# A change to a kernel

A Trainium2 kernel in raw Bass. Each change is traced through the code before it is run; then its result is given, and at the end why.

## The inputs

From the reference program:

~~~python
D_MODEL = 2048
BATCH = 1
SEQ = 512
DEPTH = 1
CTX_LEN = 256
GRID_W = 64
W_CONV = 1024
CONV_K = 3
SSM_H = 16
SSM_P = 64
W_SSM = 1024
SSM_G = W_SSM // SSM_H
W_FFT = 1024
FFT_GROUPS = 4
FFT_GW = W_FFT // FFT_GROUPS
N_BRANCH = 3
RMS_EPS = 1e-6
U_OFF = 4 * W_CONV
IN_WIDTH = 4 * W_CONV + 2 * W_SSM + 2 * W_FFT + N_BRANCH * D_MODEL
kernel_name = "hybrid_conv_s5_fnet_parallel_dit_block"
_drawn_inputs = setup_inputs
def setup_inputs(seed: int = 0) -> dict:
    key = jax.random.key(seed)
    ks = jax.random.split(key, 26)
    f32 = jnp.float32
    nrm = lambda k, shape, std: jax.random.normal(k, shape, f32) * std
    inp = {}
    inp['x'] = nrm(ks[0], (BATCH, SEQ, D_MODEL), 1.0)
    inp['c'] = nrm(ks[1], (BATCH, D_MODEL), 1.0)
    inp['ctx'] = nrm(ks[2], (BATCH, CTX_LEN, D_MODEL), 1.0)
    inp['c_ctx'] = nrm(ks[3], (D_MODEL,), 1.0)
    inp['w_ada'] = nrm(ks[4], (DEPTH, D_MODEL, 3 * D_MODEL), 0.5 * D_MODEL ** -0.5)
    inp['b_ada'] = nrm(ks[5], (DEPTH, 3 * D_MODEL), 0.01)
    inp['g_pre'] = 1.0 + nrm(ks[6], (DEPTH, D_MODEL), 0.02)
    inp['g_post'] = 1.0 + nrm(ks[7], (DEPTH, D_MODEL), 0.02)
    inp['w_in'] = nrm(ks[8], (DEPTH, D_MODEL, IN_WIDTH), D_MODEL ** -0.5)
    inp['conv_w'] = nrm(ks[9], (DEPTH, CONV_K, W_CONV), CONV_K ** -0.5)
    inp['ssm_lam_re'] = -0.5 + nrm(ks[10], (DEPTH, 2, SSM_G, SSM_P), 0.01)
    inp['ssm_lam_im'] = (math.pi * jnp.arange(SSM_P, dtype=f32)
                         + nrm(ks[11], (DEPTH, 2, SSM_G, SSM_P), 0.01))
    inp['ssm_log_dt'] = jax.random.uniform(ks[12], (DEPTH, 2, SSM_G), f32,
                                           minval=math.log(1e-3), maxval=math.log(1e-1))
    inp['ssm_b_re'] = nrm(ks[13], (DEPTH, 2, SSM_G, SSM_P, SSM_H), (2 * SSM_H) ** -0.5)
    inp['ssm_b_im'] = nrm(ks[14], (DEPTH, 2, SSM_G, SSM_P, SSM_H), (2 * SSM_H) ** -0.5)
    inp['ssm_c_re'] = nrm(ks[15], (DEPTH, 2, SSM_G, SSM_H, SSM_P), SSM_P ** -0.5)
    inp['ssm_c_im'] = nrm(ks[16], (DEPTH, 2, SSM_G, SSM_H, SSM_P), SSM_P ** -0.5)
    inp['ssm_d'] = nrm(ks[17], (DEPTH, W_SSM), 1.0)
    inp['glu_wa'] = nrm(ks[18], (DEPTH, W_SSM, W_SSM), W_SSM ** -0.5)
    inp['glu_wb'] = nrm(ks[19], (DEPTH, W_SSM, W_SSM), W_SSM ** -0.5)
    inp['fourier_w'] = nrm(ks[20], (DEPTH, W_FFT, W_FFT), W_FFT ** -0.5)
    inp['proj_a'] = nrm(ks[21], (DEPTH, W_CONV, D_MODEL), W_CONV ** -0.5)
    inp['proj_b'] = nrm(ks[22], (DEPTH, W_SSM, D_MODEL), W_SSM ** -0.5)
    inp['proj_c'] = nrm(ks[23], (DEPTH, W_FFT, D_MODEL), W_FFT ** -0.5)
    inp['w_out'] = nrm(ks[24], (DEPTH, D_MODEL, D_MODEL), D_MODEL ** -0.5)
    return inp
def setup_inputs(seed=0):
    import zlib
    import numpy as np
    out = dict(_drawn_inputs(seed))
    spreads = {}
    factors = {'ctx': 64.0,
     'c_ctx': 64.0,
     'b_ada': 4.727,
     'g_pre': 5.057,
     'g_post': 67.201,
     'ssm_lam_re': 64.0,
     'ssm_lam_im': 37.824,
     'ssm_log_dt': 44.936,
     'ssm_b_re': 55.168,
     'ssm_b_im': 54.864,
     'ssm_c_re': 54.632,
     'ssm_c_im': 52.896,
     'ssm_d': 4.103,
     'glu_wa': 3.598,
     'glu_wb': 5.848,
     'proj_b': 3.57,
     'fourier_w': 2.997,
     'proj_c': 2.998}
    for name, (base, spread) in spreads.items():
        noise = np.random.default_rng([zlib.crc32(name.encode()), seed]).standard_normal(out[name].shape)
        drawn = base * np.exp(spread * noise) if base else spread * noise
        out[name] = __import__('jax').numpy.asarray(drawn.astype(out[name].dtype))
    for name, factor in factors.items():
        out[name] = (out[name] * factor).astype(out[name].dtype)
    return out
~~~

## The kernel

This version passes the check below. Parts that the changes do not touch are left out, as marked.

~~~python
import math
import numpy as np
import concourse.bass as bass
from concourse import mybir
F32 = mybir.dt.float32
F32R = mybir.dt.float32r
I32 = mybir.dt.int32
ALU = mybir.AluOpType
ACT = mybir.ActivationFunctionType
D = 2048
T = 512
TC = 256
GRID = 64
W = 1024
H, P, G = 16, 64, 64
# ... lines 16 to 19 left out
L = 8
NC, NX = TC // L, T // L
NQ = NC + NX
TU = TC + T
GB = 128 // H
NB = G // GB
PB = GB // 2
COL = dict(xa=0, ba=W, ca=2 * W, za=3 * W, u=4 * W, zb=5 * W, f=6 * W, zc=7 * W, gl=8 * W)
NSLOT = 4
TAB = 2 * (L + 1) * 2 * GB + 2 * 2 * GB * H
GC = 256
UNIT = 8
V_BADA, V_GPRE, V_CONV, V_C, V_CC, V_END = 0, 32, 48, 72, 88, 104
class Count:
    def __init__(self, eng, sem):
        self.eng, self.sem, self.n, self.added = eng, sem, 0, 0
    def add(self, ins):
        ins.then_inc(self.sem, 1)
# ... lines 38 to 40 left out
    def wait(self, n=None):
        self.eng.wait_ge(self.sem, self.n if n is None else n)
# ... lines 43 to 59 stand in the diff
            b_re, b_im, c_re, c_im, ssm_d, glu_wa, glu_wb, fourier_w, proj_a, proj_b, proj_c, w_out,
            dft_w, dft_t, out):
# ... lines 62 to 66 left out
    def at(name, shape, off, dt=F32):
        n = int(np.prod(shape[1:])) * 4
        assert off + n <= top, (name, off, n, top)
        return nc.alloc_sbuf_tensor_at(name, shape, dt, offset=off)
# ... lines 71 to 73 left out
        def __call__(self, name, shape, dt=F32):
# ... lines 75 to 79 left out
    ident = keep("ident", [128, 128])
# ... lines 81 to 85 left out
    dtab = keep("dtab", [128, G])
    wslot_at = keep.p
    wslot = keep("wslot", [128, NSLOT, UNIT * 128])
    hx_at = keep.p
    wlo = at("wlo", [128, NSLOT, UNIT * 128], wslot_at, F32R)
# ... lines 91 to 93 left out
    whi = keep("whi", [128, 2, UNIT * 128], F32R)
# ... lines 95 to 99 left out
    PWr = r("PWr", [128, 7, 64])
    PWi = r("PWi", [128, 7, 64])
    R8 = r("R8", [128, 64])
    tab_at = r.p
    tab = r("tab", [128, TAB])
# ... lines 105 to 111 stand in the diff
    Cp = r("Cp", [128, 2, GB, (L + 1) * H])
    VT = r("VT", [128, 2, GB, 128])
    Z = at("Z", [128, 2, 2, PB, NQ], r.p - 2 * GB * 128 * 4)
    M = r("M", [128, GB, 128])
    Tl = r("Tl", [16, GB, 15 * H])
    U = r("U", [128, GB, NQ])
    S = r("S", [128, 2, 2, PB, NQ])
    PH = r("PH", [128, 2, 2, PB, NQ])
# ... lines 120 to 130 stand in the diff
    hcl_at = r.p
    hcl = r("hcl", [128, KD, TC], F32R)
# ... lines 133 to 194 left out
    y_dram = nc.dram_tensor("y_dram", (128, NB * T), F32, kind="Internal").ap()
    ss = nc.alloc_psum_tensor("ss", [128, 4, 512], F32)
    ac = nc.alloc_psum_tensor("ac", [128, 4, 512], F32)
    sem = nc.alloc_semaphore
    ada_in, u_out, gw_in = ([sem(f"{name}{i}") for i in range(n)]
                            for name, n in (("ada_in", 4), ("u_out", 2), ("gw_in", 4)))
    w_in_s = [sem(f"w_in{i}") for i in range(NSLOT)]
    ac_free = [sem(f"ac_free{i}") for i in range(4)]
    dve_s, act_s, pool_s = (sem(name) for name in ("dve_steps", "act_steps", "pool_steps"))
    vec_in, x_in, ssm_in, b_in, ada_used, w_used, id_done, vec_ps, vec_cp = map(
        sem, "vec_in x_in ssm_in b_in ada_used w_used id_done vec_ps vec_cp".split())
    sg_done, cs_done, row_cp, col_ps, col_cp, zn_done, p0_ps, p0_cp, brw_done = map(
        sem, "sg_done cs_done row_cp col_ps col_cp zn_done p0_ps p0_cp brw_done".split())
    pw_tab, bb_done, var_done, rt_done, rs_done, y_done, h_ps, h_done, ac_done = map(
# ... lines 209 to 218 stand in the diff
        sem, "ml_done o_free gate_used gate_out a_done m_done ge_in ge_th gl_sig".split())
    gl_done, pw_done, p_cp, p_ps, dft_in, zc_sig, gb_ps, gg_done, gp_in = map(
        sem, "gl_done pw_done p_cp p_ps dft_in zc_sig gb_ps gg_done gp_in".split())
    sq_done, o_done, xr_in, out_s, gpr_ps = map(
        sem, "sq_done o_done xr_in out_s gpr_ps".split())
# ... lines 224 to 235 left out
    U0, A0 = [0], [0]
# ... lines 237 to 244 left out
    def unit(k, i, j):
        per = len(stream[k][1](0)) if k < 8 else 8
        return i * per + (U0[k] + j), (U0[k] + j) % NSLOT, \
            i * (per * 16 // NSLOT) + ((U0[k] + j) // NSLOT + 1) * 16
# ... lines 249 to 251 left out
    def _(sp):
        for rr, src in ((V_BADA, b_ada[0:1, 0:2 * D]), (V_GPRE, g_pre[0:1, :]), (V_CONV, conv_w),
                        (V_C, c[0:1, :]), (V_CC, c_ctx.rearrange("(a n) -> a n", a=1))):
# ... lines 255 to 267 left out
        for i, src in enumerate((lam_re, lam_im)):
            sp.dma_start(lam[:, i, :], src[0].rearrange("d g p -> (d g) p")).then_inc(ssm_in, 16)
# ... lines 270 to 278 left out
        for n in range(4, 32):
            ada_unit(n)
            if n in EXTRAS:
                dst, src, done = others.pop(0)
                sp.dma_start(dst, src).then_inc(done, 16)
        assert not others
        def gate_loads(br, i, j):
            if j == 0 and (br or not isinstance(i, int)):
                col = i * GC + (br * 4 - 1) * GC
                if not isinstance(col, int):
                    sp.compute_val(col * 4)
                sp.wait_ge(gate_used, i * KD + br * 4 * KD)
                sp.dma_start(gate_dram[:, bass.ds(i * GC + (br * 4 - 1) * GC, GC)], gacc[:, :]).then_inc(gate_out, 16)
# ... lines 292 to 299 stand in the diff
                    sp.compute_val((i * GC + (2 * D + br * 4 * GC)) * 4)
                if br or not isinstance(i, int) or r > 3:
# ... lines 302 to 305 left out
        def u_store(i, j):
            if not isinstance(i, int):
                sp.compute_val((i * 2 + j) * (TU * 4))
            sp.wait_ge(ac_free[2 * j], i + 1)
            sp.dma_start(u_dram[:, bass.ds((i * 2 + j) * TU, TU)], uS[:, j, :]).then_inc(u_out[j], 16)
# ... lines 311 to 316 stand in the diff
            for l in range(L):
# ... lines 318 to 334 stand in the diff
        for src in (Ar[:, :, :], Ai[:, :, :]):
            for e in range(L + 1):
                sp.dma_start(tab_dram.rearrange("p (b n) -> p b n", n=TAB)[:, :, at_:at_ + 16],
                             src[:, e, :].rearrange("p (b n) -> p b n", n=16)).then_inc(tab_out, 16)
                at_ += 16
        for src in (B1, C1):
            sp.dma_start(tab_dram.rearrange("p (b n) -> p b n", n=TAB)[:, :, at_:at_ + 256],
                         src[:, :, :].rearrange("p (b c) h -> p b (c h)", c=16)).then_inc(tab_out, 16)
            at_ += 256
# ... lines 344 to 351 stand in the diff
                    cc = (ii * m + jj) * 128 + col
                    if not isinstance(cc, int):
                        sp.compute_val(cc * 4)
                    if not isinstance(u, int) or u >= NSLOT:
                        sp.wait_ge(w_used, u - (NSLOT - 1))
                    cc = (ii * m + jj) * 128 + col
                    sp.dma_start(wslot[:, s, :].rearrange("p (k c) -> p k c", k=UNIT),
                                 mat[row:row + 1024, bass.ds(cc, 128)]
                                 .rearrange("(k p) c -> p k c", p=128)).then_inc(w_in_s[s], 16)
                    if k == 0 and j % 2 and not (isinstance(i, int) and i == 0):
                        u_store(i - 1, j // 2)
                    if k == 1 and j == 1 and isinstance(i, int) and i == 0:
                        u_store(KW // 2 - 1, 0)
                        u_store(KW // 2 - 1, 1)
                        sp.wait_ge(tab_out, 16 * TAB_STORES)
                        for q in range(2):
                            sp.wait_ge(u_out[q], 8 * NB)
                        sp.wait_ge(w_used, U0[1])
                        tab_load(0)
# ... lines 371 to 383 stand in the diff
                sp.dma_start(fw_dram[r0 + 129:r0 + FGW, :].rearrange("r (a c) -> a r c", a=2),
                             fourier_w[r0 + 129:r0 + FGW, :].rearrange("r (a c) -> a r c", a=2)[:, ::-1, :])\
                    .then_inc(fw_out, 16)
            if k == 5:
                sp.wait_ge(fw_out, 32 * FG)
                sp.wait_ge(w_used, U0[5])
                sp.dma_start(dftw[:, :, :], dft_w.rearrange("(k p) c -> p k c", p=128)).then_inc(dft_in, 16)
                sp.dma_start(dftt[:, :, :, :], dft_t.rearrange("a (k p) c -> p a k c", p=128)).then_inc(dft_in, 16)
        for cb in range(4):
            for j in range(8):
                u = U0[-1] + cb * 8 + j
                sp.wait_ge(w_used, u - (NSLOT - 1))
# ... lines 396 to 398 left out
                if cb == 0 and j == 3:
                    sp.wait_ge(w_used, U0[-1])
# ... lines 401 to 413 left out
    def _(pool):
        st = Count(pool, pool_s)
# ... lines 416 to 424 left out
        def lo(k, i, j):
            u, s, _ = unit(k, i, j)
# ... lines 427 to 467 stand in the diff
        pe.wait_ge(id_done, 1)
        pe.wait_ge(vec_in, 96)
        tr(ss[:, 0, 0:V_END], vrow[:, :], ident[0:V_END, 0:V_END])
        tr(ss[:, 1, 0:G], drow[:, :, :].rearrange("n l h -> n (l h)"), ident[0:G, 0:G]).then_inc(vec_ps, 1)
# ... lines 472 to 512 left out
        for k in range(KD):
# ... lines 514 to 518 left out
            for t in range(CT):
                last = tr(ss[:, b + 1, t * 128:(t + 1) * 128], cn[:, t, k * 128:(k + 1) * 128], ident[:, :])
            last.then_inc(h_ps, 1)
# ... lines 522 to 528 stand in the diff
                pe.wait_ge(ac_free[bank], i * (ACCS[k] // 4) + ((A0[k] + a) // 4 + mix))
            for v in range(nu):
                u, s, arrived = unit(k, i, j + v)
                h = (U0[k] + j + v) % 2
                pe.wait_ge(w_hi, u + 1)
                for q in range(UNIT):
                    w = whi[:, h, q * 128:(q + 1) * 128]
                    xh, xl = rhs(v * UNIT + q)
                    mm(ac[:, bank, :], w, xh, start=(v == 0 and q == 0), stop=False)
                    mm(ac[:, bank, :], w, xl, start=False, stop=False)
                pe.wait_ge(w_lo, u + 1)
                for q in range(UNIT):
# ... lines 541 to 546 stand in the diff
                    n = i * 4 + a
                    if a >= 4 or not isinstance(n, int) or n >= 4:
                        pe.wait_ge(ac_free[a], i)
                for v in range(2):
                    u, s, _ = unit(0, i, 2 * j + v)
                    pe.wait_ge(w_hi, u + 1)
                    for q in range(UNIT):
                        n = v * UNIT + q
                        if isinstance(i, int) and i == 0 and j == 0:
                            pe.wait_ge(h_done, n + 1)
                            pe.wait_ge(hc_done, n + 1)
# ... lines 558 to 563 left out
                    pe.wait_ge(w_lo, u + 1)
                    for q in range(UNIT):
                        n = v * UNIT + q
                        w = wlo[:, s, q * 128:(q + 1) * 128]
                        f = dict(start=False, stop=(n == KD - 1))
                        mm(ac[:, 2 * j, :], w, hxh[:, n, :], **f)
# ... lines 570 to 581 stand in the diff
            product(1, b, 2, 2, 1, xs_of)
            pe.wait_ge(u_in, b * (16 * L) + 16 * L)
            for d in range(2):
                pe.wait_ge(vt_cp, 2 * b + 1 + d)
                for g in range(GB):
                    last = mm(ss[:, 2 * d + g // 4, (g % 4) * NQ:(g % 4 + 1) * NQ], VT[:, d, g, :], U[:, g, :],
                              start=True, stop=True)
                last.then_inc(s_ps, 1)
# ... lines 590 to 600 stand in the diff
            pe.wait_ge(t_add, b + 1)
# ... lines 602 to 613 stand in the diff
                    product(k, i, 3 * j, 2, 2 * j, xs_of)
                    if j == 0:
                        pe.wait_ge(*ready)
                    product(k, i, 3 * j + 2, 1, 2 * j + 1, ba_of)
# ... lines 618 to 668 left out
        for cb in range(4):
# ... lines 670 to 672 left out
            for j in range(8):
                u, s, _ = unit(8, cb, j)
# ... lines 675 to 705 left out
    def _(act):
        st = Count(act, act_s)
        a = nc.scalar.activation
        cp = lambda o, i, scale=1.0: nc.scalar.activation(o, i, ACT.Copy, scale=scale)
# ... lines 710 to 725 left out
        for h in range(H):
            for ri in range(2):
                pr = slice(64 * ri, 64 * ri + 64)
# ... lines 729 to 742 left out
        def hi(k, i, j):
            u, s, arrived = unit(k, i, j)
            if k or j > 1 or not isinstance(i, int) or i:
                act.wait_ge(w_used, u - 1)
            act.wait_ge(w_in_s[s], arrived)
            cp(whi[:, (U0[k] + j) % 2, :], wslot[:, s, :]).then_inc(w_hi, 1)
        for k in range(KD):
            act.wait_ge(ht_done, k + 1)
            cp(hxh[:, k, :], htmp[:, k % 3, 0:T])
            cp(hch[:, k, :], htmp[:, k % 3, T:TU]).then_inc(hh_done, 1)
# ... lines 753 to 755 left out
        def u_turn(i):
            for j in range(2):
                hi(0, i, 2 * j + 2)
                hi(0, i, 2 * j + 3)
                act.wait_ge(w_used, i * 4 + (2 * j + 2))
# ... lines 761 to 763 left out
                o = uS[:, j, :].rearrange("p (l c) -> p l c", c=NQ)
                cp(o[:, :, 0:NC], places(ac[:, 2 * j + 1, 0:TC])).then_inc(ac_free[2 * j + 1], 1)
# ... lines 766 to 783 stand in the diff
            if not first:
                act.wait_ge(x_done, b)
# ... lines 786 to 789 left out
                last.then_inc(vt_cp, 1)
            hi(1, b, 4)
# ... lines 792 to 808 stand in the diff
            act.wait_ge(k_ps, b + 1)
# ... lines 810 to 817 stand in the diff
            act.wait_ge(t_add, b + 1)
            if not first:
                act.wait_ge(y_ps, b)
# ... lines 821 to 833 stand in the diff
            if n >= 4:
                act.wait_ge(hl_done, n - 3)
            cp(hit[:, n % 4, :], Abr[:, sl(n, T)]).then_inc(hit_done, 1)
        act.wait_ge(hl_done, KW)
        def merge(k):
            def body(i):
                for j in range(4):
                    hi(k, i, 3 * j + 2)
                    hi(k, i, 3 * j + 3)
                    act.wait_ge(w_used, i * 12 + (U0[k] + 3 * j + 2))
                    if j:
                        freed(act, k, i, 2 * j - 1)
                    elif not isinstance(i, int) or i:
                        freed(act, k, i - 1, 7)
                    a(gsig[:, :], ac[:, (2 * j) % 4, :], ACT.Sigmoid).then_inc(ac_free[(2 * j) % 4], 1)
                    hi(k, i, 3 * j + 4)
                    if k == 2 and j % 2:
                        act.wait_ge(ge_in, i * 2 + (j + 1) // 2)
                        a(gtm1[:, :], gtm1[:, :], ACT.Tanh, scale=math.sqrt(2.0 / math.pi)).then_inc(ge_th, 1)
# ... lines 853 to 927 left out
    def _(dve):
        st = Count(dve, dve_s)
        v = nc.vector
        tt, ts_, stt, cpy = v.tensor_tensor, v.tensor_scalar, v.scalar_tensor_tensor, v.tensor_copy
        link = st.link
# ... lines 933 to 1007 left out
        for _ in range(3):
# ... lines 1009 to 1022 left out
        for n, dst in ((4, PWr[:, 0, :]), (5, PWi[:, 0, :]), (6, R8[:, :])):
            for s in range(2):
                pr = slice(64 * s, 64 * s + 64)
# ... lines 1026 to 1031 left out
        for n0, m in ((1, 1), (2, 2), (4, 4)):
# ... lines 1033 to 1035 left out
            ta = tq[:, 0:8 * m, :].rearrange("p (m a) h -> p m (a h)", m=m)
            tb = tq[:, 32:32 + 8 * m, :].rearrange("p (m a) h -> p m (a h)", m=m)
# ... lines 1038 to 1043 left out
        for n in range(6):
            re, im = PWr[:, n, :], PWi[:, n, :]
# ... lines 1046 to 1077 left out
        def context_lo(k):
            dve.wait_ge(hh_done, k + 1)
            tt(hcl[:, k, :], htmp[:, k % 3, T:TU], hch[:, k, :].bitcast(F32), ALU.subtract).then_inc(hc_done, 1)
        for k in range(KD):
# ... lines 1082 to 1084 left out
            if k >= 3:
                dve.wait_ge(h_done, k - 2)
                dve.wait_ge(hc_done, k - 2)
# ... lines 1088 to 1093 left out
        def powers(dst, A, e0, n, rev, b, d, T1, T2, tmp):
            shape = [128, GB, n, H]
# ... lines 1096 to 1099 left out
            if rev:
                o, tmp = o[:, :, ::-1, :], tmp[:, :, ::-1, :]
# ... lines 1102 to 1152 stand in the diff
            tt(zi, pr, si, ALU.mult)
            tt(t1[:, 0:n], pi, si, ALU.mult)
# ... lines 1155 to 1160 stand in the diff
                        q = Z[:, ri, d, l, :]
                        rr = R8[:, bass.ds(b * 8 + d * 4 + l, 1)]
# ... lines 1163 to 1173 stand in the diff
                tt(oa3, P_(0), S_(ri), ALU.mult)
                last = tt(ob3, P_(1), S_(1 - ri), ALU.mult)
            link(last)
            for ri in range(2):
                op = ALU.subtract if ri == 0 else ALU.add
                for s in range(2):
                    for d in range(2):
                        oa, ob = (t1[64 * s:64 * s + 64, (2 * ri + k) * 512 + d * 256:(2 * ri + k) * 512 + d * 256 + 256]
                                  .rearrange("p (l c) -> p l c", l=PB) for k in range(2))
# ... lines 1183 to 1193 stand in the diff
            tt(sg[:, :], sg[:, :], ac[:, 3, :], ALU.mult).then_inc(ac_free[3], 1)
# ... lines 1195 to 1227 stand in the diff
            if r == 0:
                if br or not isinstance(i, int):
# ... lines 1230 to 1235 left out
        def split(hi, lo, src=gt[:, :]):
            link(cpy(hi, src))
            return tt(lo, src, hi.bitcast(F32), ALU.subtract)
        by_place = lambda q: q.rearrange("p (c l) -> p l c", l=L)
        def gelu_in(b):
            dve.wait_ge(y_in, 16)
# ... lines 1242 to 1253 left out
        def merge(k, br):
            def body(i):
                for j in range(4):
                    o = mT[:, bass.ds(i * (4 * T) + j * T, T)]
                    lo(k, i, 3 * j + 2)
                    if br < 2:
                        for r in (0, 1):
                            gate_tile(br, i, 4 * j + r)
                    lo(k, i, 3 * j + 3)
                    if br < 2:
                        for r in (2, 3):
                            gate_tile(br, i, 4 * j + r)
                    freed(dve, k, i, 2 * j)
                    dve.wait_ge(w_used, i * 12 + (U0[k] + 3 * j + 3))
                    free = ac_free[(2 * j + 1) % 4]
                    if br and (j or not isinstance(i, int) or i):
                        dve.wait_ge(m_done, i * 4 + (16 * (br - 1) + j))
                    tt(o if br == 0 else gtm2[:, :], ac[:, (2 * j + 1) % 4, :], gsig[:, :], ALU.mult)\
                        .then_inc(free, 1)
                    lo(k, i, 3 * j + 4)
                    if br == 0 and j % 2:
                        gelu_in(i * 2 + j // 2)
                        gelu_out(i * 2 + j // 2)
                    if br:
                        freed(dve, k, i, 2 * j + 1)
                        tt(o if br == 1 else gt[:, :], o, gtm2[:, :], ALU.add).then_inc(m_done, 1)
                    if br == 2:
                        dve.wait_ge(m_done, i * 4 + (16 + j + 1))
                        n = bass.ds(i * 4 + j, 1)
# ... lines 1283 to 1289 stand in the diff
        def glu_turn(i):
            for j in range(4):
# ... lines 1292 to 1298 left out
                dve.wait_ge(w_used, i * 16 + (U0[3] + 4 * j + 4))
# ... lines 1300 to 1361 left out
        for cb in range(4):
            for j in range(2 if cb else 9, 10 if cb < 3 else 8):
                lo(8, cb, j)
            for t in range(TT):
                dve.wait_ge(sq_done, 4 * cb + t + 1)
                w = slice(cb * 512, cb * 512 + 512)
                tt(Og[:, t, w], (ac, ss)[cb % 2][:, t, :], GG[:, w], ALU.mult).then_inc(o_free, 1)
# ... lines 1369 to 1375 left out
        for t in range(TT):
            for h in range(2):
                o = Og[:, t, h * D // 2:(h + 1) * D // 2]
                stt(o, o, small[:, 52 + t:53 + t], xr[:, t, h * D // 2:(h + 1) * D // 2], ALU.mult, ALU.add)\
# ... lines 1380 to 1386 stand in the diff
         'fourier_w', 'proj_a', 'proj_b', 'proj_c', 'w_out']
def fourier_tables():
# ... lines 1389 to 1405 left out
        args.append(nc.dram_tensor(name, a.shape, mybir.dt.from_np(a.dtype), kind="ExternalInput").ap())
# ... lines 1407 to 1410 left out
~~~

## The check

Each version is built for the chip and then run in the instruction-level simulator with its race detector on. The run must end, and the outputs must be finite and agree with the reference within bounds. A version can fail by a data race, a semaphore race, a deadlock, NaN or inf, wrong values, a read of memory that it has not written, or a refusal by the build. The simulator fills memory that was never written with NaN and refuses most reads of bytes that still belong to an earlier tile. The race detector takes semaphore waits and drains, with what follows from them, as order. Queue order serves between TensorE's matmuls and transposes, except in the row-tile case below; on another engine it does not order a compute instruction's write after an earlier compute instruction's read, whatever the distance. It also counts as data races, when nothing orders them, two engines on one PSUM bank and 32-partition quadrant, reads included; two matmuls from different row tiles of one tiling mode into one bank and quadrant; and two Pool instructions in which different Q7 cores both read or both write the same 16 partitions, the cores being counted from each operand's start partition. A wait on an engine's compute instruction covers its earlier compute instructions. Most reads of SBUF or PSUM bytes last written under another tensor's name are refused, padding included.

## Change 1, to the kernel above

~~~diff
--- before.py
+++ after.py
@@ -43,17 +43,19 @@
     def link(self, ins):
         self.add(ins)
         self.wait()
-def repeat(eng, n, body, counts=(), peel=0):
+def repeat(eng, n, body, counts=(), peel=0, tail=0):
     starts = [c.n for c, _ in counts]
     for i in range(peel):
         body(i)
-    if peel < n:
-        with eng.Fori(peel, n) as i:
+    if peel < n - tail:
+        with eng.Fori(peel, n - tail) as i:
             for (c, per), s in zip(counts, starts):
                 c.n = i * per + s
             body(i)
     for (c, per), s in zip(counts, starts):
-        c.n = s + n * per
+        c.n = s + (n - tail) * per
+    for i in range(n - tail, n):
+        body(i)
 def sl(i, size):
     return bass.ds(i * size, size)
 def program(nc, x, c, ctx, c_ctx, w_ada, b_ada, g_pre, g_post, w_in, conv_w, lam_re, lam_im, log_dt,
@@ -105,7 +107,6 @@
     tAr, tAi = (tab[:, n * (L + 1) * 16:(n + 1) * (L + 1) * 16].rearrange("p (e c) -> p e c", c=16) for n in range(2))
     tB1, tC1 = (tab[:, 2 * (L + 1) * 16 + n * 256:2 * (L + 1) * 16 + (n + 1) * 256]
                 .rearrange("p (c h) -> p c h", h=H) for n in range(2))
-    ys = r("ys", [128, GB, NX])
     block_at = r.p
     V = r("V", [128, 2, GB, L * H])
     t1 = r("t1", [128, GB * (L + 1) * H * 2])
@@ -120,11 +121,15 @@
     X = r("X", [128, 2, PB, 2, NX])
     B2 = r("B2", [128, 2, GB, H])
     C2 = r("C2", [128, 2, GB, H])
-    gph = r("gph", [128, 2, 8, 32])
+    yo = r("yo", [128, T])
     xas = r("xas", [128, T])
     cv = r("cv", [128, T])
     cy = r("cy", [128, T])
     sg = r("sg", [128, T])
+    yt = r("yt", [NX, GB * 128])
+    Elo = r("Elo", [128, 2, 64, 16])
+    Ehi = r("Ehi", [128, 2, 64, NQ // 16])
+    dd = r("dd", [H, GB, H])
     hch = at("hch", [128, KD, TC], abr_at, F32R)
     htmp = at("htmp", [128, 3, TU], tab_at)
     r = Region(tab_at + 3 * TU * 4)
@@ -209,10 +214,10 @@
         sem, "pw_tab bb_done var_done rt_done rs_done y_done h_ps h_done ac_done".split())
     v_done, vt_ps, vt_cp, s_ps, s_cp, k_ps, t_cp, t_add, cp_done = map(
         sem, "v_done vt_ps vt_cp s_ps s_cp k_ps t_cp t_add cp_done".split())
-    m_in, x_done, y_ps, y_pre, ph_done, sig_done, bc2, fw_out, hc_done = map(
-        sem, "m_in x_done y_ps y_pre ph_done sig_done bc2 fw_out hc_done".split())
-    zeroed, y128_ps, mix_done, tab_out, tab_in, u_in, us_done, y_out, y_in = map(
-        sem, "zeroed y128_ps mix_done tab_out tab_in u_in us_done y_out y_in".split())
+    m_in, x_done, y_ps, sig_done, bc2, fw_out, hc_done = map(
+        sem, "m_in x_done y_ps sig_done bc2 fw_out hc_done".split())
+    zeroed, y128_ps, mix_done, tab_out, tab_in, u_in, yt_cp, yb_ps, yb_cp, y_out, y_in = map(
+        sem, "zeroed y128_ps mix_done tab_out tab_in u_in yt_cp yb_ps yb_cp y_out y_in".split())
     ht_done, hh_done, w_hi, w_lo, hit_done, hl_done, hs_done, b2_done, ba_done = map(
         sem, "ht_done hh_done w_hi w_lo hit_done hl_done hs_done b2_done ba_done".split())
     ml_done, o_free, gate_used, gate_out, a_done, m_done, ge_in, ge_th, gl_sig = map(
@@ -292,8 +297,7 @@
             if j == 0 and br == 0 and isinstance(i, int):
                 sp.wait_ge(a_done, NB)
                 y_store(NB - 1)
-                sp.wait_ge(y_out, 16 * L * NB)
-                sp.wait_ge(y_ps, NB)
+                sp.wait_ge(y_out, 16 * NB)
                 sp.dma_start(yin[:, :], y_dram[:, :]).then_inc(y_in, 16)
             for r in range(4 * j, 4 * j + 4):
                 if not isinstance(i, int):
@@ -311,6 +315,7 @@
         def tab_load(b):
             if not isinstance(b, int):
                 sp.compute_val(b * (TAB * 4))
+            if not isinstance(b, int) or b:
                 sp.wait_ge(cp_done, b)
             sp.dma_start(tab[:, :], tab_dram[:, bass.ds(b * TAB, TAB)]).then_inc(tab_in, 16)
         def u_load(b):
@@ -318,17 +323,14 @@
                 if not isinstance(b, int):
                     sp.compute_val((b * TU + l * NQ) * 4)
                     sp.wait_ge(y_ps, b)
-                    sp.wait_ge(us_done, b)
                 sp.dma_start(U[H * l:H * l + H, :, :],
                              u_dram.rearrange("(g h) n -> h g n", h=H)[:, :, bass.ds(b * TU + l * NQ, NQ)])\
                     .then_inc(u_in, 16)
         def y_store(b):
-            for l in range(L):
-                if not isinstance(b, int):
-                    sp.compute_val((b * T + l * NX) * 4)
-                sp.wait_ge(y_pre, b + 1)
-                sp.dma_start(y_dram.rearrange("(g h) n -> h g n", h=H)[:, :, bass.ds(b * T + l * NX, NX)],
-                             ys[H * l:H * l + H, :, :]).then_inc(y_out, 16)
+            if not isinstance(b, int):
+                sp.compute_val(b * (T * 4))
+            sp.wait_ge(yb_cp, b + 1)
+            sp.dma_start(y_dram[:, bass.ds(b * T, T)], yo[:, :]).then_inc(y_out, 16)
         sp.wait_ge(bb_done, 1)
         sp.wait_ge(p0_cp, 3)
         at_ = 0
@@ -344,8 +346,6 @@
         for k, (turns, units) in enumerate(stream):
             per = len(units(0))
             def body(i):
-                if k == 1 and not (isinstance(i, int) and i == 0):
-                    tab_load(i)
                 for j, (mat, row, col, (ii, m, jj)) in enumerate(units(i)):
                     u = i * per + (U0[k] + j)
                     s = (U0[k] + j) % NSLOT
@@ -371,13 +371,16 @@
                         u_load(0)
                     if k == 1 and j == 3 and not (isinstance(i, int) and i == 0):
                         u_load(i)
+                    if k == 1 and j == 4 and not (isinstance(i, int) and i == 0):
                         y_store(i - 1)
+                    if k == 1 and j == 5 and not (isinstance(i, int) and i == NB - 1):
+                        tab_load(i + 1)
                     if k == 5 and j == 2 and isinstance(i, int):
                         sp.wait_ge(gate_used, D // GC * KD)
                         sp.dma_start(gate_dram[:, D - GC:D], gacc[:, :]).then_inc(gate_out, 16)
                     if k in (2, 4) and j % 3 == 2:
                         gate_loads(k // 2 - 1, i, j // 3)
-            repeat(sp, turns, body, peel=(1 if k < 3 or k == 5 else 0))
+            repeat(sp, turns, body, peel=(1 if k < 3 or k == 5 else 0), tail=(1 if k == 1 else 0))
             if k in (1, 2, 3, 4):
                 r0 = (k - 1) * FGW
                 sp.dma_start(fw_dram[r0:r0 + 129, :], fourier_w[r0:r0 + 129, :]).then_inc(fw_out, 16)
@@ -427,41 +430,11 @@
             pool.wait_ge(w_hi, u + 1)
             g.tensor_tensor(wlo[:, s, :], wslot[:, s, :], whi[:, (U0[k] + j) % 2, :].bitcast(F32), ALU.subtract)\
                 .then_inc(w_lo, 1)
-        def conv_turn(b):
-            if not (isinstance(b, int) and b == 0):
-                pool.wait_ge(x_done, b)
-            re, im = (PH[:, ri].rearrange("p d l q -> p (d l) q") for ri in range(2))
-            n, lev = 1, 0
-            while n < NQ:
-                m = min(n, NQ - n)
-                pr, pi = (w[:, lev, sl(b, 8)].unsqueeze(2).to_broadcast([128, 8, m]) for w in (PWr, PWi))
-                g.tensor_tensor(re[:, :, n:n + m], re[:, :, 0:m], pr, ALU.mult)
-                g.tensor_tensor(im[:, :, n:n + m], re[:, :, 0:m], pi, ALU.mult)
-                ta = gph[:, 0, :, 0:m]
-                tb = gph[:, 1, :, 0:m]
-                g.tensor_tensor(ta, im[:, :, 0:m], pi, ALU.mult)
-                st.link(g.tensor_tensor(tb, im[:, :, 0:m], pr, ALU.mult))
-                g.tensor_tensor(re[:, :, n:n + m], re[:, :, n:n + m], ta, ALU.subtract)
-                last = g.tensor_tensor(im[:, :, n:n + m], im[:, :, n:n + m], tb, ALU.add)
-                n, lev = n + m, lev + 1
-                if n < NQ:
-                    st.link(last)
-                if lev == 5:
-                    lo(1, b, 2)
-                if lev == 6:
-                    lo(1, b, 3)
-            last.then_inc(ph_done, 1)
-            for j in range(4, 10):
-                lo(1, b, j)
         for j in range(2):
             lo(0, 0, j)
         for i in range(KW // 2):
             for j in range(2, 6):
                 lo(0, i, j)
-        pool.wait_ge(w_used, U0[1])
-        g.memset(PH[:, 0, :, :, 0:1].rearrange("p d l q -> p (d l) q"), 1.0)
-        st.link(g.memset(PH[:, 1, :, :, 0:1].rearrange("p d l q -> p (d l) q"), 0.0))
-        repeat(pool, NB, conv_turn, [(st, 13)], peel=1)
     @blk.tensor
     def _(pe):
         mm, tr = nc.tensor.matmul, nc.tensor.transpose
@@ -522,7 +495,7 @@
         xs_of = lambda q: (hxh[:, q, :], hxl[:, q, :])
         ba_of = lambda q: (bah[:, q, :], bal[:, q, :])
         b2_of = lambda q: (b2nd[:, q, 0, :], b2nd[:, q, 1, :])
-        def product(k, i, j, nu, a, rhs):
+        def product(k, i, j, nu, a, rhs, mid=None):
             bank = a % 4
             mix = MIX if k >= 6 and bank < 2 else 0
             if A0[k] + a >= 4 or not isinstance(i, int) or i:
@@ -541,6 +514,8 @@
                     last = mm(ac[:, bank, :], wlo[:, s, q * 128:(q + 1) * 128], rhs(v * UNIT + q)[0],
                               start=False, stop=(v == nu - 1 and q == UNIT - 1))
                 last.then_inc(w_used, 1)
+                if mid is not None and v == 0:
+                    mid()
         def u_turn(i):
             for j in range(2):
                 for a in (2 * j, 2 * j + 1):
@@ -570,12 +545,20 @@
                         last = mm(ac[:, 2 * j + 1, 0:TC], w, hch[:, n, :], **f)
                     last.then_inc(w_used, 1)
         repeat(pe, KW // 2, u_turn, peel=1)
+        def y_back(b):
+            pe.wait_ge(yt_cp, 1)
+            pe.wait_ge(yt_cp, b)
+            for l in range(L):
+                last = tr(ss[:, 3, l * NX:(l + 1) * NX],
+                          yt[:, l * 128:(l + 1) * 128], ident[0:NX, 0:NX])
+            last.then_inc(yb_ps, 1)
         def conv_turn(b):
-            product(1, b, 0, 2, 0, xs_of)
+            first = isinstance(b, int) and b == 0
+            product(1, b, 0, 2, 0, xs_of, mid=None if first else (lambda: y_back(b)))
             pe.wait_ge(v_done, b + 1)
-            if not (isinstance(b, int) and b == 0):
-                pe.wait_ge(y_pre, b)
             for d in range(2):
+                if d and not first:
+                    pe.wait_ge(yb_cp, b)
                 for g in range(GB):
                     last = tr(ss[:, 2 * d + g // 4, (g % 4) * 128:(g % 4 + 1) * 128], V[:, d, g, :], ident[:, :])
                 last.then_inc(vt_ps, 1)
@@ -590,11 +573,12 @@
             product(1, b, 4, 2, 2, xs_of)
             pe.wait_ge(s_cp, 2 * b + 2)
             pe.wait_ge(cp_done, b + 1)
-            for d in range(2):
-                for g in range(GB):
+            for n in range(4):
+                for dq in range(4):
+                    d, g = dq // 2, 4 * (dq % 2) + n
                     at0 = (L - 1) * H if d == 0 else 0
                     cp0 = 0 if d == 0 else H
-                    last = mm(ss[0:H, 2 * d + g // 4, (g % 4) * 128:(g % 4 + 1) * 128],
+                    last = mm(ss[32 * dq:32 * dq + H, 0, n * 128:(n + 1) * 128],
                               V[:, d, g, at0:at0 + H], Cp[:, d, g, cp0:cp0 + L * H], start=True, stop=True)
             last.then_inc(k_ps, 1)
             product(1, b, 6, 2, 3, xs_of)
@@ -602,12 +586,13 @@
             pe.wait_ge(x_done, b + 1)
             pe.wait_ge(m_in, b * 128 + 128)
             for g in range(GB):
-                o = ss[:, 0, g * NX:(g + 1) * NX]
-                mm(o, M[:, g, :], U[:, g, NC:NQ], start=True, stop=False)
-                mm(o, Cp[:, 0, g, H:(L + 1) * H], X[:, 0, g // 2, g % 2, :], start=False, stop=False)
-                last = mm(o, Cp[:, 1, g, 0:L * H], X[:, 1, g // 2, g % 2, :], start=False, stop=True)
+                o = ss[0:NX, g // 4, (g % 4) * 128:(g % 4 + 1) * 128]
+                mm(o, U[:, g, NC:NQ], M[:, g, :], start=True, stop=False)
+                mm(o, X[:, 0, g // 2, g % 2, :], Cp[:, 0, g, H:(L + 1) * H], start=False, stop=False)
+                last = mm(o, X[:, 1, g // 2, g % 2, :], Cp[:, 1, g, 0:L * H], start=False, stop=True)
             last.then_inc(y_ps, 1)
         repeat(pe, NB, conv_turn, peel=1)
+        y_back(NB)
         def merge(k, ready):
             def body(i):
                 for j in range(4):
@@ -766,18 +751,32 @@
                 act.wait_ge(ac_free[2 * j + 1], i + 1)
                 cp(o[:, :, NC:NQ], places(ac[:, 2 * j, :])).then_inc(ac_free[2 * j], 1)
         repeat(act, KW // 2, u_turn, peel=1)
-        def conv_turn(b):
-            first = isinstance(b, int) and b == 0
-            if not first:
+        def turned_tables(b):
+            act.wait_ge(tab_in, b * 16 + 16)
+            if not (isinstance(b, int) and b == 0):
                 act.wait_ge(v_done, b)
                 act.wait_ge(cp_done, b)
-            act.wait_ge(tab_in, b * 16 + 16)
             for T2, T1, sign in ((B2, tB1, -1.0), (C2, tC1, 1.0)):
                 s1, s2 = T1[64:128], T1[0:64]
                 cp(T2[0:64].rearrange("p d g h -> p (d g) h"), s1, sign)
                 last = cp(T2[64:128].rearrange("p d g h -> p (d g) h"), s2, 1.0 if sign < 0 else -1.0)
             last.then_inc(bc2, 1)
+        def y_cols(b):
+            act.wait_ge(y_ps, b)
+            cp(yt[:, :].rearrange("c (l g h) -> c g l h", g=GB, l=L),
+               ss[0:NX, 0:2, :].rearrange("c q (g l h) -> c (q g) l h", l=L, h=H)).then_inc(yt_cp, 1)
+        def y_rows(b):
+            act.wait_ge(yb_ps, b)
+            if not (isinstance(b, int) and b == 1):
+                act.wait_ge(y_out, b * 16 - 16)
+            cp(yo[:, :], ss[:, 3, :]).then_inc(yb_cp, 1)
+        def conv_turn(b):
+            first = isinstance(b, int) and b == 0
+            if not first:
+                y_cols(b)
             hi(1, b, 2)
+            if not first:
+                y_rows(b)
             hi(1, b, 3)
             act.wait_ge(w_used, b * 8 + (U0[1] + 2))
             cp(xas[:, :], ac[:, 0, :]).then_inc(ac_free[0], 1)
@@ -792,17 +791,16 @@
             hi(1, b, 5)
             for d in range(2):
                 act.wait_ge(s_ps, 2 * b + (d + 1))
-                for q in range(2):
-                    for ri in range(2):
-                        for s in range(2):
-                            src = ss[64 * ri:64 * ri + 64, 2 * d + q, 0:4 * NQ].rearrange(
-                                "p (l s c) -> p l s c", l=2, s=2)[:, :, s, :]
-                            dst = S[64 * s:64 * s + 64, ri, d, 2 * q:2 * q + 2, :]
-                            if d == 0:
-                                last = cp(dst, src)
-                            else:
-                                cp(dst[:, :, 0:NC], src[:, :, NC - 1::-1])
-                                last = cp(dst[:, :, NC:NQ], src[:, :, NQ - 1:NC - 1:-1])
+                for ri in range(2):
+                    for s in range(2):
+                        src = ss[64 * ri:64 * ri + 64, 2 * d:2 * d + 2, 0:4 * NQ].rearrange(
+                            "p q (l s c) -> p q l s c", l=2, s=2)[:, :, :, s, :]
+                        dst = S[64 * s:64 * s + 64, ri, d, :, :].rearrange("p (q l) c -> p q l c", q=2)
+                        if d == 0:
+                            last = cp(dst, src)
+                        else:
+                            cp(dst[:, :, :, 0:NC], src[:, :, :, NC - 1::-1])
+                            last = cp(dst[:, :, :, NC:NQ], src[:, :, :, NQ - 1:NC - 1:-1])
                 last.then_inc(s_cp, 1)
             hi(1, b, 6)
             hi(1, b, 7)
@@ -810,8 +808,8 @@
             if not first:
                 act.wait_ge(m_in, b * 128)
             for q in range(2):
-                back = ss[0:H, 2 + q, :].rearrange("p (g c) -> p g c", g=4)
-                forth = ss[0:H, q, :].rearrange("p (g c) -> p g c", g=4)
+                back = ss[64 + 32 * q:64 + 32 * q + H, 0, :].rearrange("p (g c) -> p g c", g=4)
+                forth = ss[32 * q:32 * q + H, 0, :].rearrange("p (g c) -> p g c", g=4)
                 cp(Tl[:, 4 * q:4 * q + 4, 0:128], back)
                 last = cp(Tl[:, 4 * q:4 * q + 4, 128:240], forth[:, :, H:128])
             last.then_inc(t_cp, 1)
@@ -821,13 +819,18 @@
             for j in range(L):
                 act.dma_start(M[H * j:H * j + H, :, :], Tl[:, :, (L - 1 - j) * H:(L - 1 - j) * H + 128])\
                    .then_inc(m_in, 16)
+            if not (isinstance(b, int) and b == NB - 1):
+                turned_tables(b + 1)
             hi(1, b, 8)
             hi(1, b, 9)
             act.wait_ge(w_used, b * 8 + (U0[1] + 8))
             if not first:
                 act.wait_ge(a_done, b)
             a(sg[:, :], ac[:, 3, :], ACT.Sigmoid).then_inc(sig_done, 1)
-        repeat(act, NB, conv_turn, peel=1)
+        turned_tables(0)
+        repeat(act, NB, conv_turn, peel=1, tail=1)
+        y_cols(NB)
+        y_rows(NB)
         act.wait_ge(cp_done, NB)
         act.wait_ge(a_done, NB)
         for n in range(KW):
@@ -1102,51 +1105,91 @@
             w1, w2 = (q.unsqueeze(2).to_broadcast(shape) for q in (T1, T2))
             tt(o, br, w1, ALU.mult)
             return tt(tmp, bi, w2, ALU.mult), o
-        def conv_turn(b):
-            dyn = not isinstance(b, int)
+        def lo(k, i, j):
+            u, s, _ = unit(k, i, j)
+            dve.wait_ge(w_hi, u + 1)
+            tt(wlo[:, s, :], wslot[:, s, :], whi[:, (U0[k] + j) % 2, :].bitcast(F32), ALU.subtract)\
+                .then_inc(w_lo, 1)
+        def unit_phases():
+            tmp = S[:, :, :, :, :].rearrange("p a d l c -> p (a d l c)")
+            for E, lev0, count in ((Elo, 0, 16), (Ehi, 4, NQ // 16)):
+                v.memset(E[:, 0, :, 0:1].rearrange("p m c -> p (m c)"), 1.0)
+                link(v.memset(E[:, 1, :, 0:1].rearrange("p m c -> p (m c)"), 0.0))
+                n, lev = 1, lev0
+                while n < count:
+                    m = min(n, count - n)
+                    pr, pi = (w[:, lev, :].unsqueeze(2).to_broadcast([128, 64, m]) for w in (PWr, PWi))
+                    er, ei_ = E[:, 0, :, 0:m], E[:, 1, :, 0:m]
+                    ta, tb = (tmp[:, q * 512:q * 512 + 64 * m].rearrange("p (a m) -> p a m", m=m) for q in range(2))
+                    tt(E[:, 0, :, n:n + m], er, pr, ALU.mult)
+                    tt(E[:, 1, :, n:n + m], er, pi, ALU.mult)
+                    tt(ta, ei_, pi, ALU.mult)
+                    link(tt(tb, ei_, pr, ALU.mult))
+                    tt(E[:, 0, :, n:n + m], E[:, 0, :, n:n + m], ta, ALU.subtract)
+                    link(tt(E[:, 1, :, n:n + m], E[:, 1, :, n:n + m], tb, ALU.add))
+                    n, lev = n + m, lev + 1
+        def phases(b):
+            shape = [128, 8, NQ // 16, 16]
+            hr, hi_ = (Ehi[:, ri, sl(b, 8), :].unsqueeze(3).to_broadcast(shape) for ri in range(2))
+            lr, li = (Elo[:, ri, sl(b, 8), :].unsqueeze(2).to_broadcast(shape) for ri in range(2))
+            by = lambda q: q.rearrange("p (m h l) -> p m h l", m=8, l=16)
+            pr, pi = (PH[:, ri].rearrange("p d l c -> p (d l c)") for ri in range(2))
+            ta, tb = t1[:, 0:8 * NQ], t1[:, 8 * NQ:16 * NQ]
+            tt(by(pr), hr, lr, ALU.mult)
+            tt(by(pi), hr, li, ALU.mult)
+            tt(by(ta), hi_, li, ALU.mult)
+            link(tt(by(tb), hi_, lr, ALU.mult))
+            tt(pr, pr, ta, ALU.subtract)
+            link(tt(pi, pi, tb, ALU.add))
+        def state_mults(b):
             dve.wait_ge(bc2, b + 1)
-            if dyn or b:
+            if not (isinstance(b, int) and b == 0):
                 dve.wait_ge(k_ps, b)
-                dve.wait_ge(y_ps, b)
             for d in range(2):
                 tmp = t1[:, d * 1152:d * 1152 + 1024].rearrange("p (g m h) -> p g m h", g=GB, m=L)
                 last, o = powers(V[:, d], (tAr, tAi), 0, L, d == 0, b, d, tB1[:, d * 8:d * 8 + 8, :],
                                  B2[:, d], tmp)
             link(last)
+        def state_adds():
             for d in range(2):
                 tmp = t1[:, d * 1152:d * 1152 + 1024]
                 o = V[:, d].rearrange("p g m -> p (g m)")
                 last = tt(o, o, tmp, ALU.add)
             last.then_inc(v_done, 1)
+        def conv_turn(b):
+            dyn = not isinstance(b, int)
+            f = lambda q: q.rearrange("p d l c -> p (d l c)")
             dve.wait_ge(v_done, b + 1)
+            if dyn or b:
+                dve.wait_ge(y_ps, b)
             for d in range(2):
                 tmp = t1[:, d * 1152:d * 1152 + 1152].rearrange("p (g m h) -> p g m h", g=GB, m=L + 1)
                 last, o = powers(Cp[:, d], (tAr, tAi), 0, L + 1, d == 1, b, d,
                                  tC1[:, d * 8:d * 8 + 8, :], C2[:, d], tmp)
             link(last)
+            lo(1, b, 2)
             for d in range(2):
                 o = Cp[:, d].rearrange("p g m -> p (g m)")
                 last = tt(o, o, t1[:, d * 1152:(d + 1) * 1152], ALU.add)
             last.then_inc(cp_done, 1)
+            lo(1, b, 3)
             dve.wait_ge(cp_done, b + 1)
+            phases(b)
+            tt(dd[:, :, :], ident[0:H, 0:H].unsqueeze(1).to_broadcast([H, GB, H]),
+               dtab[0:H, sl(b, GB)].unsqueeze(2).to_broadcast([H, GB, H]), ALU.mult)
+            lo(1, b, 4)
             dve.wait_ge(w_used, b * 8 + (U0[1] + 4))
             freed(dve, 1, b, 0)
             tt(cv[:, :], ac[:, 1, :], xas[:, :], ALU.mult).then_inc(ac_free[1], 1)
             freed(dve, 1, b, 1)
-            dve.wait_ge(u_in, b * (16 * L) + 16 * L)
-            if dyn or b:
-                dve.wait_ge(y_out, b * (16 * L))
-            tt(ys[:, :, :], U[:, :, NC:NQ], dtab[:, sl(b, GB)].unsqueeze(2).to_broadcast([128, GB, NX]), ALU.mult)\
-                .then_inc(us_done, 1)
             cw = lambda k: vcv[:, bass.ds(b * 3 + k, 1)]
             rows_of = lambda q: q[:, :].rearrange("p (r c) -> p r c", c=GRID)
             link(ts_(cy[:, :], cv[:, :], cw(1), None, ALU.mult))
             y3, c3 = rows_of(cy), rows_of(cv)
             link(stt(y3[:, :, 1:], c3[:, :, :GRID - 1], cw(0), y3[:, :, 1:], ALU.mult, ALU.add))
             link(stt(y3[:, :, :GRID - 1], c3[:, :, 1:], cw(2), y3[:, :, :GRID - 1], ALU.mult, ALU.add))
+            lo(1, b, 5)
             dve.wait_ge(s_cp, 2 * b + 2)
-            dve.wait_ge(ph_done, b + 1)
-            f = lambda q: q.rearrange("p d l c -> p (d l c)")
             sr, si, pr, pi, zr, zi = (f(q[:, ri]) for q in (S, PH, Z) for ri in range(2))
             n = 2 * PB * NQ
             tt(zr, pr, sr, ALU.mult)
@@ -1155,6 +1198,7 @@
             link(tt(t1[:, n:2 * n], pi, sr, ALU.mult))
             tt(zr, zr, t1[:, 0:n], ALU.add)
             link(tt(zi, zi, t1[:, n:2 * n], ALU.subtract))
+            lo(1, b, 6)
             for ri in range(2):
                 for d in range(2):
                     for l in range(PB):
@@ -1163,11 +1207,17 @@
                         last = v.tensor_tensor_scan(S[:, ri, d, l, :], rr.to_broadcast([128, NQ]), q, 0.0,
                                                     ALU.mult, ALU.add)
             link(last)
+            lo(1, b, 7)
+            dve.wait_ge(t_cp, b + 1)
+            for q in range(2):
+                o = dd[:, 4 * q:4 * q + 4, :]
+                last = tt(o, o, ss[32 * q:32 * q + H, 0, :].rearrange("p (g c) -> p g c", g=4)[:, :, 0:H], ALU.add)
+            link(last)
+            o = Tl[:, :, 112:128]
+            tt(o, o, dd[:, :, :], ALU.add).then_inc(t_add, 1)
             w = slice(NC - 1, NQ - 1)
-            ta, tb = (t1[:, n * i:n * i + 512].rearrange("p (d l c) -> p d l c", d=2, l=PB) for i in range(2))
             g3 = lambda q: q.rearrange("p d l c -> p (d l) c")
             P_, S_ = (lambda ri: g3(PH[:, ri])[:, :, w]), (lambda ri: g3(S[:, ri])[:, :, w])
-            xs = []
             for ri in range(2):
                 oa, ob = (t1[:, (2 * ri + k) * 512:(2 * ri + k + 1) * 512] for k in range(2))
                 oa3, ob3 = (q.rearrange("p (m c) -> p m c", c=NX) for q in (oa, ob))
@@ -1183,11 +1233,14 @@
                         dst = X[64 * ri:64 * ri + 64, d, :, s, :]
                         last = tt(dst if d == 0 else dst[:, :, ::-1], oa, ob, op)
             last.then_inc(x_done, 1)
-            dve.wait_ge(t_cp, b + 1)
-            for q in range(2):
-                o = Tl[:, 4 * q:4 * q + 4, 112:128]
-                last = tt(o, o, ss[0:H, q, :].rearrange("p (g c) -> p g c", g=4)[:, :, 0:H], ALU.add)
-            last.then_inc(t_add, 1)
+            dve.wait_ge(x_done, b + 1)
+            more = dyn or b < NB - 1
+            if more:
+                state_mults(b + 1)
+            lo(1, b, 8)
+            if more:
+                state_adds()
+            lo(1, b, 9)
             dve.wait_ge(w_used, b * 8 + (U0[1] + 8))
             dve.wait_ge(sig_done, b + 1)
             tt(cy[:, :], cy[:, :], ac[:, 2, :], ALU.mult).then_inc(ac_free[2], 1)
@@ -1195,33 +1248,27 @@
             freed(dve, 1, b, 2)
             freed(dve, 1, b, 3)
             tt(Abr[:, sl(b, T)], cy[:, :], sg[:, :], ALU.mult).then_inc(a_done, 1)
-            dve.wait_ge(y_ps, b + 1)
-            dve.wait_ge(us_done, b + 1)
-            yo = ys[:, :, :].rearrange("p g c -> p (g c)")
-            tt(yo, yo, ss[:, 0, :], ALU.add).then_inc(y_pre, 1)
         st.add(cpy(vcv[:, :].rearrange("p (b k) -> p k b", k=3),
                    vecs[:, V_CONV:V_CONV + 24].rearrange("p (k b) -> p k b", k=3)))
         st.wait()
+        dve.wait_ge(tab_out, 16 * TAB_STORES)
+        unit_phases()
         dve.wait_ge(w_used, U0[1])
-        dve.wait_ge(tab_out, 16 * TAB_STORES)
         for j in range(2):
             dve.wait_ge(u_out[j], 8 * NB)
-        repeat(dve, NB, conv_turn, [(st, CONV_STEPS)], peel=1)
+        state_mults(0)
+        state_adds()
+        dve.wait_ge(w_lo, U0[1] + 2)
+        repeat(dve, NB, conv_turn, [(st, CONV_STEPS)], peel=1, tail=1)
         dve.wait_ge(a_done, NB)
-        dve.wait_ge(y_pre, NB)
+        dve.wait_ge(yb_cp, NB)
         dve.wait_ge(y_ps, NB)
         dve.wait_ge(m_in, 128 * NB)
-        dve.wait_ge(y_out, 16 * L * NB)
         for n in range(KW):
             src = Abr[:, sl(n, T)]
             dve.wait_ge(hit_done, n + 1)
             tt(bal[:, n, :], src, hit[:, n % 4, :].bitcast(F32), ALU.subtract).then_inc(hl_done, 1)
             cpy(bah[:, n, :], src).then_inc(hs_done, 1)
-        def lo(k, i, j):
-            u, s, _ = unit(k, i, j)
-            dve.wait_ge(w_hi, u + 1)
-            tt(wlo[:, s, :], wslot[:, s, :], whi[:, (U0[k] + j) % 2, :].bitcast(F32), ALU.subtract)\
-                .then_inc(w_lo, 1)
         def gate_tile(br, i, r):
             n = i * KD + (br * 4 * KD + r)
             dve.wait_ge(gw_in[r % 4], i * 64 + (br * 256 + r // 4 * 16 + 16))
@@ -1283,7 +1330,6 @@
                         split(mhi[:, n, :].rearrange("p a t -> p (a t)"),
                               mlo[:, n, :].rearrange("p a t -> p (a t)")).then_inc(ml_done, 1)
             repeat(dve, KD // 4, body, [(st, (10, 0, 4)[br])], peel=(1 if br < 2 else 0))
-        dve.wait_ge(w_lo, U0[2] + 2)
         merge(2, 0)
         freed(dve, 2, 3, 5)
         freed(dve, 2, 3, 7)
@@ -1380,7 +1426,7 @@
                     .then_inc(o_done, 1)
     block.__exit__(None, None, None)
 EXTRAS = (5, 6, 8, 9, 11, 13, 15, 17, 19, 21)
-CONV_STEPS = 9
+CONV_STEPS = 12
 TAB_STORES = 2 * (L + 1) + 2
 NAMES = ['x', 'c', 'ctx', 'c_ctx', 'w_ada', 'b_ada', 'g_pre', 'g_post', 'w_in', 'conv_w', 'ssm_lam_re',
          'ssm_lam_im', 'ssm_log_dt', 'ssm_b_re', 'ssm_b_im', 'ssm_c_re', 'ssm_c_im', 'ssm_d', 'glu_wa', 'glu_wb',
~~~

### Trace

1. Diff hunks, in order.
 - `repeat`: new `tail`; the last turns run with a Python int `i`.
 - SBUF: drops `ys`, `gph`; adds `yo`, `yt`, `Elo`, `Ehi`, `dd`.
 - Semaphores: `y_pre`, `ph_done`, `us_done` go; `yt_cp`, `yb_ps`, `yb_cp` come.
 - SP: `tab_load` guard, `u_load` loses the `us_done` wait, `y_store` is one DMA from `yo`, `tab_load(i + 1)` at j == 5, `tail=1` for k == 1.
 - Pool: `conv_turn` and the PH memsets are removed.
 - PE: `mid`, `y_back`; k matmuls go to four quadrants of bank 0; y matmuls are swapped into `ss[0:NX, 0:2]`.
 - ACT: `turned_tables`, `y_cols`, `y_rows`, merged S copies, `Tl` from quadrants, tail 1.
 - DVE: `lo` moves here, `unit_phases`, `phases`, `state_mults`/`state_adds` a turn ahead, `dd`, `CONV_STEPS` 12, tail 1.

2. `repeat` with n = 8, peel = 1, tail = 1: body(0) as int, Fori over 1..6, body(7) as int. Counts: inside the loop `c.n = i * per + s`; after it `c.n = s + 7 * 12`, then body(7) adds its own. DVE links in one turn: Cp 1, phases 2, cy 3, Z 2, scan 1, dd 1, oa3/ob3 1, `state_mults` 1, total 12. Turn 7 skips `state_mults` and adds 11, counted as it goes. That agrees with `CONV_STEPS = 12`.

3. Since turn 7 now has an int index, every test `isinstance(i, int)` in the k == 1 bodies needs a look. Before, the only int there was 0.
 - `tab_load`: `if not isinstance(b, int) or b: sp.wait_ge(cp_done, b)`. Int 1 (from turn 0) waits.
 - `y_store(6)` from turn 7: only `compute_val` is conditional; `sp.wait_ge(yb_cp, b + 1)` always runs.
 - `turned_tables`: `not (isinstance(b, int) and b == 0)`, correct for nonzero ints.
 - DVE `dyn or b`, correct.
 - `u_load`: `if not isinstance(b, int):` holds both `sp.compute_val(...)` and `sp.wait_ge(y_ps, b)`. For b = 7 the wait is not emitted.

4. Does another wait cover `u_load(7)`? It writes all of `U` by eight DMAs, issued at j == 3 of turn 7. The last PE readers of `U` in turn 6 are the y matmuls, `mm(o, U[:, g, NC:NQ], M[:, g, :], ...)`, whose end is `y_ps` = 7.
 - SP's slot wait at j = 3: u = U0[1] + 59, so `w_used` >= U0[1] + 56. That value is reached by turn 6's unit 7, the last of `product(1, b, 6, 2, 3, xs_of)`. PE then still has `t_add`, `x_done` and `m_in` to wait for before it reads `U`.
 - SP's other waits after `u_load(6)`: turn 6 j = 4, `yb_cp` 6; turn 6 j = 5, `cp_done` 7. DVE signals `cp_done` 7 in turn 6 before phases, long before x_done. Neither follows the y matmuls.
 - The unit DMAs of turn 7, j = 0..3, need only `w_used` up to U0[1] + 56. `y_store(6)`, whose `yb_cp` 7 would imply `y_ps` 7, comes at j = 4, after the load.
 So nothing orders the DMA write of `U` after turn 6's PE read.

5. Could that still be harmless because PE is early? PE's y matmuls need `m_in` at 6 * 128 + 128, which waits for `t_add` and then ACT's DMAs into `M`. SP passes at unit 7's `w_used`, without waiting for those. The load may well land first, so turn 6 could also take turn 7's inputs. The Trainium skill's DMA page says, of a DMA that depends on an earlier DMA, that the order an author has is the completion semaphore, with the issuing engine waiting; here the earlier access is PE's read, and SP's wait for `y_ps` 7 is missing.

6. Turns 1 to 6: `b` is dynamic, so `y_ps` b is waited for. Dropping `us_done` is sound there, since DVE no longer reads `U`. Turn 0 has no earlier reader within the loop.

7. PSUM. y matmuls fill banks 0 and 1, partitions 0 to 63; `y_cols` reads them, and PE's next writes there follow `yt_cp` b in `y_back`. `y_back` writes bank 3, read by `y_rows`; the d = 1 transposes wait for `yb_cp`. k matmuls write bank 0 after `s_cp`; ACT reads, then DVE after `t_cp`; PE overwrites after `t_add`. These hold. Groups in one bank run one after another, so their `first_mm` clears harm nothing.

8. Legality. The dd add takes one PSUM input at partition 0 or 32 and one SBUF input at 0. K outputs begin at 0, 32, 64, 96. y: K = 128, 64 by 128 out. `y_back`: `ident[0:64, 0:64]`, out [128, 64]. All fit.

9. DVE order. `state_mults(b + 1)` waits for `bc2` b + 2 and `k_ps` b + 1, so V and B2 are settled; `dve.wait_ge(x_done, b + 1)` clears t1. Cp is rewritten after `y_ps` b.

10. Deadlock? SP at j = 5 waits for `cp_done` i + 1; DVE needs `lo(1, b, 2)` before it, whose unit was loaded at j = 2. ACT's `y_cols` precedes `hi(1, b, 2)` and needs only `y_ps` b. PE's `mid` needs `yt_cp` b. No cycle.

11. `unit_phases()` writes `S`, `Elo`, `Ehi` before `dve.wait_ge(w_used, U0[1])`, and this region is overlaid by the u-phase tensors. `hcl` lies at tab_at + 9216 to 25600, below `S` at 52864. The tensors after it are left out, so this stays open. The SBUF growth is 17920 - 4096 = 13824 bytes; the total cannot be formed.

12. Weighing: the certain fault is `u_load(7)`, made by `tail=1` on SP while the guard on `y_ps` still tests only the type. It lacks order on every schedule, so the detector should report PE's read of `U` against the DMA's write, before any output is compared. A data race is forecast.

Verdict before the run: it fails with a data race (chance of passing: 5 in 100).

### Result

The version failed with a data race.

~~~text
RaceCondition: Single-core race (core 0)
READ(U_73) without proper synchronization with prior op WRITE(U_73) that updates u_in to 912, but this READ only waited on u_in >= 896. The prior op is SDMA packets on HWDGE queue of SP (qSPDynamicHW) engines 0,1,2,3,4,5,6,7,8,9,10,11,12,13,14,15 (#225 on engine 0).
Prior Instruction I-509 :  SP DMACopy out=[dt.float32@U_73_set:[[768, 16], [96, 8], [1, 96]]] in=[dt.float32@u_dram_set+5376:[[6144, 16], [98304, 8], [1, 96]]] queue=qSPDynamicHW mode=Copy oob_is_err=True cce_op=AluOpType.bypass single_packet=False ant_dge_precooked=True  update:S[u_in]+=16
Current Instruction I-3084 :  PE Matmult wait:S[m_in]>=R[PE_tmp_2922] out=[dt.float32@ss_set:[[2048, 64], [1, 128]]] in=[dt.float32@M_71_set:[[1024, 128], [1, 128]], dt.float32@U_73_set+32:[[768, 128], [1, 64]]] start_tensor_calc=True stop_tensor_calc=False tile_size=(128, 64) tile_position=(0, 0) 
~~~

## Trying a fix

Step 4 found it. The DMA raising `u_in` to 912 = 7 * 128 + 16 is `u_load(7)`'s first, source offset 5376 = 7 * 768; PE's y matmul waited for 896, turn 6's count. `tail=1` makes b an int, so the type guard drops `sp.wait_ge(y_ps, b)`. Every nonzero turn needs that wait.

~~~diff
--- before.py
+++ after.py
@@ -323,4 +323,5 @@
                 if not isinstance(b, int):
                     sp.compute_val((b * TU + l * NQ) * 4)
+                if not isinstance(b, int) or b:
                     sp.wait_ge(y_ps, b)
                 sp.dma_start(U[H * l:H * l + H, :, :],
~~~

`u_load(7)` now waits for `y_ps` 7, after turn 6's last read of `U`, as turns 1 to 6 already do. Those y matmuls need only weights loaded before this point, so no cycle appears. The open risk is behind the loop: DVE no longer waits for the final `y_out`, and if `bah` or `bal`, whose places are left out, overlay `yo`, the last store races. The earlier turns ran without a report, so a pass is likelier. Chance of passing: 77 in 100.

The patched version passed the check.

The pass confirms that `y_ps` 7 ahead of `u_load(7)` brings no deadlock and that no second fault shows in the check; the patched version was not run on a chip. The patch cures the fault and adds no more order than turns 1 to 6 already have. It gives up no part of the change, and the printed code shows no other place to mend. The feared race on `yo` was not reported.

## Why change 1 failed

The deciding rule comes from the message: a semaphore wait must order a DMA's write of `U` against the PE access next to it. Before the change, turns 1 to 7 all ran in the Fori with a dynamic index, so the type-only guard always emitted the wait. On a chip turn 6 could take turn 7's inputs: the Trainium skill's DMA page says any semaphore wait happens on the issuing sequencer before dispatch, and none that SP makes before this load covers turn 6's y matmuls.

The trace in hindsight. The forecast of a data race was right, and by the real cause, which steps 3 and 4 found. Recounted, U0[1] + 59 - 3 = U0[1] + 56, 12 links a turn and 13824 bytes of growth hold. Step 11 left the overlay of `S`, `Elo` and `Ehi` on the u-phase tensors open because lines are left out; the patched version keeps that code, so the check is satisfied there, while a chip stays unsettled. The deadlock, PSUM and operand checks of steps 7, 8 and 10 are likewise borne out by the patched version's pass in the simulator.

To carry over. When a loop helper starts to run a later trip with a plain int index, list every `isinstance(i, int)` test in the bodies it drives and check that a test meant to leave out trip 0 alone does not now skip a semaphore wait that the later trip needs.
